# A change to a kernel

A Trainium2 kernel in Tile. Each change is traced through the code before it is run; then its result is given, and at the end why.

## The inputs

From the reference program:

~~~python
D_MODEL = 1024
BATCH = 1
SEQ = 256
DEPTH = 1
SB_HEADS = 8
SB_HEAD_DIM = 64
SB_WIDTH = SB_HEADS * SB_HEAD_DIM
DIFF_HEADS = 4
DIFF_HEAD_DIM = 64
DIFF_V_DIM = 2 * DIFF_HEAD_DIM
DIFF_QK_WIDTH = DIFF_HEADS * 2 * DIFF_HEAD_DIM
DIFF_V_WIDTH = DIFF_HEADS * DIFF_V_DIM
N_BRANCHES = 2
IN_WIDTH = 3 * SB_WIDTH + 2 * DIFF_QK_WIDTH + DIFF_V_WIDTH + N_BRANCHES * D_MODEL
Q_BLOCK = 128
N_EXPERTS = 32
TOP_K = 4
D_EXPERT = D_MODEL
SWIGLU_LIMIT = 7.0
SWIGLU_ALPHA = 1.702
RMS_EPS = 1e-6
N_MOD = 6
kernel_name = 'hybrid_sb_diffattn_moe_block'
_drawn_inputs = setup_inputs
def setup_inputs(seed: int = 0) -> dict:
    key = jax.random.key(seed)
    ks = jax.random.split(key, 24)
    D = D_MODEL
    L = DEPTH
    def nrm(k, shape, std):
        return jax.random.normal(k, shape, jnp.float32) * std
    return {
        'x': nrm(ks[0], (BATCH, SEQ, D), 1.0),
        'c': nrm(ks[1], (BATCH, D), 1.0),
        'w_mod': nrm(ks[2], (L, D, N_MOD * D), 0.5 * D ** -0.5),
        'b_mod': nrm(ks[3], (L, N_MOD * D), 0.01),
        'g_pre_mix': 1.0 + nrm(ks[4], (L, D), 0.05),
        'g_post_mix': 1.0 + nrm(ks[5], (L, D), 0.05),
        'w_in': nrm(ks[6], (L, D, IN_WIDTH), D ** -0.5),
        'lambda_q1': nrm(ks[7], (L, DIFF_HEAD_DIM), 0.1),
        'lambda_k1': nrm(ks[8], (L, DIFF_HEAD_DIM), 0.1),
        'lambda_q2': nrm(ks[9], (L, DIFF_HEAD_DIM), 0.1),
        'lambda_k2': nrm(ks[10], (L, DIFF_HEAD_DIM), 0.1),
        'g_subln': 1.0 + nrm(ks[11], (L, DIFF_V_DIM), 0.05),
        'w_branch_sb': nrm(ks[12], (L, SB_WIDTH, D), SB_WIDTH ** -0.5),
        'w_branch_diff': nrm(ks[13], (L, DIFF_V_WIDTH, D), DIFF_V_WIDTH ** -0.5),
        'w_out': nrm(ks[14], (L, D, D), D ** -0.5),
        'g_pre_ffn': 1.0 + nrm(ks[15], (L, D), 0.05),
        'g_post_ffn': 1.0 + nrm(ks[16], (L, D), 0.05),
        'w_router': nrm(ks[17], (L, D, N_EXPERTS), D ** -0.5),
        'b_router': nrm(ks[18], (L, N_EXPERTS), 0.01),
        'w_gate_up': nrm(ks[19], (L, N_EXPERTS, D, 2 * D_EXPERT), D ** -0.5),
        'b_gate_up': nrm(ks[20], (L, N_EXPERTS, 2 * D_EXPERT), 0.01),
        'w_down': nrm(ks[21], (L, N_EXPERTS, D_EXPERT, D), D_EXPERT ** -0.5),
        'b_down': nrm(ks[22], (L, N_EXPERTS, D), 0.01),
    }
def setup_inputs(seed=0):
    import zlib
    import numpy as np
    out = dict(_drawn_inputs(seed))
    spreads = {}
    factors = {'lambda_k1': 200.0,
     'lambda_q2': 8.0,
     'lambda_k2': 8.0,
     'g_post_ffn': 4.062,
     'b_router': 2.814,
     'b_gate_up': 8.0,
     'b_down': 8.0,
     'lambda_q1': 64.0}
    for name, (base, spread) in spreads.items():
        noise = np.random.default_rng([zlib.crc32(name.encode()), seed]).standard_normal(out[name].shape)
        drawn = base * np.exp(spread * noise) if base else spread * noise
        out[name] = __import__('jax').numpy.asarray(drawn.astype(out[name].dtype))
    for name, factor in factors.items():
        out[name] = (out[name] * factor).astype(out[name].dtype)
    return out
~~~

## The kernel

This version passes the check below. Parts that the changes do not touch are left out, as marked.

~~~python
from contextlib import ExitStack
import concourse.bass as bass
import concourse.tile as tile
from concourse import mybir
from concourse._compat import with_exitstack
FT = mybir.dt.float32
FR = mybir.dt.float32r
I32 = mybir.dt.int32
U32 = mybir.dt.uint32
AF = mybir.ActivationFunctionType
OP = mybir.AluOpType
AX = mybir.AxisListType
PSUM = bass.MemoryType.PSUM
D = 1024
S = 256
NK = D // 128
E = 32
TOPK = 4
EPS = 1e-6
LAM_INIT = 0.2
N_SPLIT = 2
EXP_LN = "natural_log_exp_and_others"
N_LATE = 6
CHUNKS = ((64, 32), (96, 32), (128, 64), (192, 64))
class Slots:
    def __init__(self, nc):
        self.nc = nc
        self.items = []
        self.queue = {}
        self.gone = set()
        self.pools = {}
        self.tiles = {}
        self.parts = {}
        self.halves = {}
        self.issued = 0
    def occupant(self, name, slot):
        self.queue.setdefault(slot, []).append(name)
    def add(self, src, shape, slot, pieces=1):
        self.items.append((src, shape, slot, pieces))
        self.occupant(len(self.items) - 1, slot)
        return len(self.items) - 1
    def ready(self, name, slot):
        q = self.queue[slot]
        at = q.index(name)
        return slot in self.pools and all(o in self.gone for o in q[:at])
    def pump(self):
        while self.issued < len(self.items):
# ... lines 48 to 50 left out
            t = self.pools[slot].tile([128] + list(shape), FT, name=f"w{slot}", tag=f"w{slot}")
# ... lines 52 to 64 left out
    def again(self, i, slot):
        src, shape, _, _ = self.items[i]
        self.tiles[i] = self.pools[slot].tile([128] + list(shape), FT, name=f"w{slot}", tag=f"w{slot}")
        self.nc.sync.dma_start(self.tiles[i], src)
    def data(self, name, slot, shape, dt=FT):
        assert self.ready(name, slot), name
        return self.pools[slot].tile(shape, dt, name=name, tag=f"w{slot}")
    def done(self, *names):
        self.gone.update(names)
        self.pump()
    def get(self, i):
        return self.tiles[i]
@with_exitstack
def hybrid_layer(ctx: ExitStack, tc: tile.TileContext, x, c, w_mod, b_mod, g_pre_mix, g_post_mix,
# ... lines 79 to 82 left out
    mm = nc.tensor.matmul
    W = Slots(nc)
    def rows_of(src, q, n):
        return src[q * n * 128:(q + 1) * n * 128].rearrange("(k p) f -> p k f", p=128)
    def mod_item(g, q, slot, pieces=1):
        c0, width = MODS[g]
        n = 4096 // width
        i_mod.setdefault(g, []).append(W.add(rows_of(w_mod[0, :, c0:c0 + width], q, n), (n, width), slot, pieces))
    def win_item(g, slot, pieces=1):
        i_win.append(W.add(w_in[0, :, g * 512:(g + 1) * 512].rearrange("(k p) f -> p k f", p=128), (8, 512), slot,
                           pieces))
    MODS = {"g": (2048, 1024), "h": (3072, 1024), "s": (4096, 1024), "f": (5120, 1024)}
# ... lines 95 to 120 left out
    def moe_slot():
        return order[(len(W.items) - i_moe) % len(order)]
# ... lines 123 to 129 left out
    early = ctx.enter_context(tc.tile_pool(name="early", bufs=1))
    for slot in range(8):
        W.pools[slot] = early
    keep = ctx.enter_context(tc.tile_pool(name="keep", bufs=1))
    small = ctx.enter_context(tc.tile_pool(name="small", bufs=2))
    nc.scalar.preload_act_table_set(EXP_LN)
    rows = keep.tile([89, 128], FT, name="rows")
    xt = keep.tile([128, 2, D], FT, name="xt")
# ... lines 138 to 148 left out
    ident = keep.tile([128, 128], FT, name="ident")
    nc.gpsimd.memset(ident, 0.0)
    nc.gpsimd.affine_select(out=ident, in_=ident, pattern=[[1, 128]], compare_op=OP.not_equal, fill=1.0,
                            base=0, channel_multiplier=-1)
    ones = keep.tile([128, 128], FT, name="ones")
    nc.vector.memset(ones, 1.0)
    eps = keep.tile([128, 1], FT, name="eps")
    nc.vector.memset(eps, EPS)
    iota = keep.tile([128, S], FT, name="iota")
    nc.gpsimd.iota(iota, pattern=[[1, S]], base=1, channel_multiplier=0, allow_small_or_imprecise_dtypes=True)
    cols = keep.tile([128, 89], FT, name="cols")
    modc = keep.tile([128, 48], FT, name="modc")
    af = keep.tile([128, NK], FT, name="af")
    bcol = keep.tile([128, E * 16], FT, name="bcol")
    br = keep.tile([128, E], FT, name="br")
    nc.gpsimd.dma_start(br, bass.AP(tensor=b_router.tensor, offset=b_router.offset, ap=[[0, 128], [1, E]]))
    ggf = keep.tile([128, NK], FT, name="ggf")
    comb = keep.tile([128, 2, E], FT, name="comb")
    rank = keep.tile([128, 2, E], FT, name="rank")
    cnt = keep.tile([1, 2, E + 1], I32, name="cnt")
    rs = keep.tile([128, 2], FT, name="rs")
    m8 = keep.tile([128, 2, 8], FT, name="m8")
    oh = keep.tile([128, 2, TOPK, E], FT, name="oh")
    msk = keep.tile([128, 2, E], FT, name="msk")
    def col(name, n=NK):
        return cols[:, cuts[name]:cuts[name] + n]
    state_act = {}
    def rstd_of(ssum, n, name, w=1, more=None, out=None):
        r = small.tile([128, w], FT, name=name + "_r") if out is None else out
        bias = eps
        if more is not None:
            bias = small.tile([128, 1], FT, name="rb")
            nc.scalar.activation(bias, more, AF.Identity, bias=eps, scale=1.0 / n)
        nc.scalar.activation(r, ssum, AF.Ln, bias=bias, scale=1.0 / n)
        state_act["exp"] = nc.scalar.activation(r, r, AF.Exp, scale=-0.5)
        return r
    class Mod:
        def __init__(self, g, psp, sbp, mtag, ptag, stag):
            self.g, self.psp, self.sbp, self.ptag, self.stag = g, psp, sbp, ptag, stag
            self.c0, self.width = MODS[g]
            self.w = self.width // 4
            self.ps = psp.tile([128, self.w], FT, name="ps_mod", tag=mtag)
        def step(self, q):
            n = 4096 // self.width
            wt = W.get(i_mod[self.g][q])
            for kk in range(n):
                k = q * n + kk
                for s in range(4):
                    state_act["step"] = mm(self.ps[32 * s:32 * s + 32, :], cact[:, k, :],
                                           wt[:, kk, self.w * s:self.w * (s + 1)],
                                           start=(k == 0), stop=(k == NK - 1), skip_group_check=True)
            W.done(i_mod[self.g][q])
        def spread(self, k):
            wt = W.get(i_mod[self.g][k // 4])[:, k % 4, :]
            if k == 0:
                self.acc = self.sbp.tile([128, self.width], FT, name="mod_acc", tag="macc", bufs=1)
                nc.vector.tensor_scalar(self.acc, wt, sg[:, k:k + 1], None, op0=OP.mult)
            else:
                nc.vector.scalar_tensor_tensor(self.acc, wt, sg[:, k:k + 1], self.acc, op0=OP.mult, op1=OP.add)
            if k % 4 == 3:
                W.done(i_mod[self.g][k // 4])
        def gather_spread(self):
            for s in range(4):
                mm(self.ps[32 * s:32 * s + 32, :], ones[:, :32], self.acc[:, self.w * s:self.w * (s + 1)],
                   start=True, stop=True, skip_group_check=True)
            self.finish()
        def finish(self):
            rw = self.sbp.tile([128, self.w], FT, name="mod_rows", tag=self.stag)
            nc.vector.tensor_copy(rw, self.ps)
            nj = self.w // 128
            pt = self.psp.tile([128, nj, 128], FT, name="ps_modt", tag=self.ptag)
            for j in range(nj):
                state_act["mod"] = nc.tensor.transpose(pt[:, j, :], rw[:, j * 128:(j + 1) * 128], ident)
            m0 = self.c0 // 128
            b0 = cuts["b_mod"] + m0
            nc.vector.tensor_tensor(
                modc[:, m0:m0 + 4 * nj].rearrange("p (s j) -> p s j", j=nj),
                pt[:, :, 0:128:32].rearrange("p j s -> p s j"),
                cols[:, b0:b0 + 4 * nj].rearrange("p (s j) -> p s j", j=nj), op=OP.add)
    def mod(m):
        return modc[:, 8 * m:8 * m + 8]
    def bcast_row(dst, colt, psp, ptag):
        for h in range(2):
            pb = psp.tile([128, 4, 128], FT, name="ps_bc", tag=ptag)
            for j in range(4):
                k = 4 * h + j
                nc.tensor.transpose(pb[:, j, :], colt[:, k:k + 1].to_broadcast([128, 128]), ident)
            nc.vector.tensor_copy(dst[h], pb.rearrange("p a b -> p (a b)"))
    left = ExitStack()
    mq = left.enter_context(tc.tile_pool(name="mixl", bufs=1))
    def close_left():
        left.close()
        W.pools[8] = W.pools[9] = ctx.enter_context(tc.tile_pool(name="late", bufs=1))
        W.pump()
    with tc.tile_pool(name="mix", bufs=1, side="right") as mp, \
            tc.tile_pool(name="work", bufs=3, side="right") as wk, \
            tc.tile_pool(name="psp", bufs=3, space=PSUM) as psp, tc.tile_pool(name="psa", bufs=4, space=PSUM) as psa, \
            tc.tile_pool(name="psm", bufs=1, space=PSUM) as psm:
        def proj_ps(shape, name):
            return psp.tile(shape, FT, name=name, tag="p")
        def att_ps(shape, name):
            return psa.tile(shape, FT, name=name, tag="a")
        def wk3(shape, name, dt=FT):
            return wk.tile(shape, dt, name=name, tag="tc", bufs=3)
        cact = mp.tile([128, NK, 32], FT, name="cact")
        wra = mp.tile([128, NK, E], FT, name="wra")
        cst = mp.tile([128, E], FT, name="cst")
        sumi = mp.tile([128, E], FT, name="sumi")
        nc.vector.tensor_reduce(sumi, ident.rearrange("p (s e) -> p e s", e=E), AX.X, OP.add)
        wr = mp.tile([128, NK, E], FT, name="wr")
        nc.gpsimd.dma_start(wr, w_router[0].rearrange("(k p) e -> p k e", p=128))
        nuinc = mp.tile([128, 128], FT, name="nuinc")
        nc.gpsimd.memset(nuinc, -1.0)
        nc.gpsimd.affine_select(out=nuinc, in_=nuinc, pattern=[[-1, 128]], compare_op=OP.is_ge, fill=0.0,
                                base=0, channel_multiplier=1)
        ustr = mp.tile([128, 128], FT, name="ustr")
        nc.gpsimd.tensor_tensor(ustr, ones, nuinc, op=OP.add)
        nones = mp.tile([128, 128], FT, name="nones")
        nc.vector.memset(nones, -1.0)
        dist = mp.tile([128, 384], FT, name="dist")
        for qb in range(2):
            dq = dist[:, 128 * qb:128 + 256 * qb]
            n = 128 * (qb + 1)
            nc.gpsimd.iota(dq, pattern=[[1, n]], base=-128 * qb, channel_multiplier=-1,
                           allow_small_or_imprecise_dtypes=True)
            nc.gpsimd.affine_select(out=dq, in_=dq, pattern=[[-1, n]], compare_op=OP.is_ge, fill=-1.0e37,
                                    base=128 * qb, channel_multiplier=1)
        lv = mp.tile([128, 4, 64], FT, name="lv")
        for i, src in enumerate((lambda_q1, lambda_k1, lambda_q2, lambda_k2)):
            nc.gpsimd.dma_start(lv[:, i, :], bass.AP(tensor=src.tensor, offset=src.offset, ap=[[0, 128], [1, 64]]))
        y1 = W.data("y1", 6, [128, 2, D])
        for t in range(2):
            ss = small.tile([128, 1], FT, name="ss")
# ... lines 282 to 285 left out
        for k2 in range(4):
            py = att_ps([128, 2, S], "ps_y")
            for a in range(2):
                k = 2 * k2 + a
                for t in range(2):
                    nc.tensor.transpose(py[:, a, t * 128:(t + 1) * 128], y1[:, t, k * 128:(k + 1) * 128], ident)
            pys.append(py)
        W.done("y1")
        pc = psm.tile([128, 128], FT, name="ps_c", tag="m")
        nc.tensor.transpose(pc[:, :89], rows, ident[:89, :89])
        nc.vector.tensor_copy(cols, pc[:, :89])
        sg = mp.tile([128, NK], FT, name="sg")
# ... lines 298 to 300 left out
        nc.vector.tensor_tensor(sg, sg, col("c"), op=OP.mult)
        nc.vector.tensor_copy(cact, sg[:, :, None].to_broadcast([128, NK, 32]))
        am = mp.tile([128, NK], FT, name="am")
        hT = mq.tile([128, 2, NK, S], FR, name="hT", tag="hT")
        def mod_half(g, half):
            m = Mod((g, half), psm, wk, "m", "m", "tc")
            m.step(0)
            m.finish()
        def make_h(half):
            ks = slice(4 * half, 4 * half + 4)
            nc.vector.scalar_tensor_tensor(am[:, ks], mod(1)[:, ks], 1.0, col("g_pre_mix")[:, ks], op0=OP.add,
                                           op1=OP.mult)
            for k in range(4 * half, 4 * half + 4):
                hx = wk3([128, S], "hx")
                nc.scalar.activation(hx, pys[k // 2][:, k % 2, :], AF.Identity, bias=mod(0)[:, k:k + 1],
                                     scale=am[:, k:k + 1])
                nc.vector.tensor_copy(hT[:, 0, k, :], hx)
                state_act["h"] = nc.vector.tensor_tensor(hT[:, 1, k, :], hx, hT[:, 0, k, :].bitcast(FT),
                                                         op=OP.subtract)
        def split(w):
            hi = mq.tile(list(w.shape), FR, name="whi", tag="wh", bufs=N_SPLIT)
            lo = mq.tile(list(w.shape), FR, name="wlo", tag="wl", bufs=N_SPLIT)
            nc.scalar.copy(hi, w)
            nc.vector.tensor_tensor(lo, w, hi.bitcast(FT), op=OP.subtract)
            return hi, lo
        def passes(w_pair, x_pair):
            return ((w_pair[0], x_pair[0]), (w_pair[0], x_pair[1]), (w_pair[1], x_pair[0]))
# ... lines 328 to 351 left out
        def next_quarter():
            split_ahead(N_SPLIT)
            return ready.pop(0)
        banks = {}
        def unit_T(g, q, evac):
# ... lines 357 to 359 left out
            for f in range(4):
# ... lines 361 to 367 left out
                if q == 3 and f % 2 and evac:
                    evac(f - 1, ps)
        def unit_V(g, q, dst):
            if q == 0:
                banks[g] = [proj_ps([128, 512], "ps_v") for _ in range(2)]
            wp = next_quarter()
            for t in range(2):
# ... lines 375 to 380 left out
                if q == 3:
                    nc.scalar.copy(dst[:, t, :], ps)
        def to(dst, scale=None):
            def evac(f0, ps):
                if f0:
                    nc.vector.tensor_scalar(dst[:, f0:f0 + 2, :], ps, scale or 1.0, None, op0=OP.mult)
                else:
                    nc.scalar.activation(dst[:, f0:f0 + 2, :], ps, AF.Copy, scale=scale or 1.0)
            return evac
        data = {}
        def unit(g, q):
# ... lines 392 to 394 left out
            if g == 3 and q == 0:
                df = W.data("df", 5, [128, 3, 4, S])
                data["df"] = (df[:, 0], df[:, 1], df[:, 2].rearrange("p (t a) s -> p t (a s)", t=2))
                yT = W.data("yT", 7, [128, 2, 2, 4, S], FR)
                data["ys"] = (yT[:, 0, 0], yT[:, 0, 1])
                data["yd"] = (yT[:, 1, 0], yT[:, 1, 1])
            if g == 6 and q == 0:
                data["gt"] = W.data("gt", 6, [128, 16, S])
            if g < 6:
                d = data["sb" if g < 3 else "df"][g % 3]
                if g % 3 == 2:
                    unit_V(g, q, d)
                else:
                    unit_T(g, q, to(d, None if g % 3 else 0.125))
            else:
                unit_T(g, q, to(data["gt"][:, 4 * (g - 6):4 * (g - 5), :]))
        sbt = {}
        def diagonal(t):
            dg = t.rearrange("p (a b) -> p a b", b=128)[:, 0:3:2, :]
            nc.gpsimd.affine_select(out=dg, in_=dg, pattern=[[0, 2], [1, 128]], compare_op=OP.is_gt, fill=0.0,
                                    base=0, channel_multiplier=-1)
        def sb_z(hp):
            qs, ks, _ = data["sb"]
            pzs = [att_ps([128, 384], "ps_z") for _ in range(2)]
            for b in range(2):
                for s in range(2):
                    q = qs[64 * s:64 * s + 64, hp, 128 * b:]
                    kk = ks[64 * s:64 * s + 64, hp, 128 * b:128 * b + 128]
                    mm(pzs[s][:, 256 * b:256 + 128 * b], kk, q, start=(b == 0), stop=False, skip_group_check=True)
            rms = []
            for s in range(2):
                ab = wk.tile([128, 384], FT, name="ab", tag="ta", bufs=4)
                nc.scalar.activation(ab, pzs[s], AF.Abs)
                nc.scalar.activation(ab, ab, AF.Exp, scale=-1.0)
                nc.scalar.activation(ab, ab, AF.Ln, bias=1.0)
                rm = wk.tile([128, 384], FT, name="rm", tag="tb", bufs=2)
                nc.vector.scalar_tensor_tensor(rm, pzs[s], 0.0, ab, op0=OP.max, op1=OP.add)
                diagonal(rm)
                rms.append(rm)
            sbt[hp] = (pzs, rms)
        def sb_c(hp):
            pzs, rms = sbt[hp]
            aTs = []
            for pz, rm in zip(pzs, rms):
                mm(pz, nuinc, rm, start=False, stop=False, skip_group_check=True)
                mm(pz[:, 128:256], nones, rm[:, 256:384], start=False, stop=True, skip_group_check=True)
                aT = wk3([128, 384], "aT")
                nc.scalar.activation(aT, pz, AF.Exp)
                diagonal(aT)
                aTs.append(aT)
            sbt[hp] = aTs
        def sb_o(hp):
            aTs = sbt[hp]
            vs = data["sb"][2]
            ys = data["ys"]
            po = att_ps([128, S], "ps_o")
            for b in range(2):
                for s in range(2):
                    h = 2 * hp + s
                    mm(po[64 * s:64 * s + 64, 128 * b:], vs[:, b, h * 64:(h + 1) * 64],
                       aTs[s][:, 256 * b:256 + 128 * b], start=(b == 0), stop=(b == 1), skip_group_check=True)
            nc.scalar.copy(ys[0][:, hp, :], po)
            nc.vector.tensor_tensor(ys[1][:, hp, :], po, ys[0][:, hp, :].bitcast(FT), op=OP.subtract)
            if hp == 3:
                W.done("sb")
        lp = mp.tile([128, 2, 64], FT, name="lp")
        ls = mp.tile([128, 2], FT, name="ls")
        lam = mp.tile([128, 1], FT, name="lam")
        gsub = mp.tile([128, 1], FT, name="gsub")
        def find_lambda():
            with tc.issue_after(state_act["h"].ins):
                nc.vector.tensor_tensor(lp, lv[:, 0:4:2, :], lv[:, 1:4:2, :], op=OP.mult)
            nc.vector.tensor_reduce(ls, lp, AX.X, OP.add)
            nc.scalar.activation(ls, ls, AF.Exp)
            nc.vector.tensor_tensor(lam, ls[:, 0:1], ls[:, 1:2], op=OP.subtract)
            nc.vector.tensor_scalar(lam, lam, LAM_INIT, None, op0=OP.add)
            nc.vector.tensor_scalar(gsub, col("g_subln", 1), 1.0 - LAM_INIT, None, op0=OP.mult)
        dft = {}
        cut = (slice(0, 128), slice(128, 384))
        def df_z(h):
            qd, kd, _ = data["df"]
            slope = 2.0 ** (-2.0 * (h + 1))
            mx = small.tile([128, 2, 2], FT, name="mx")
            sm = small.tile([128, 2, 2], FT, name="sm")
# ... lines 479 to 484 left out
            for s in range(2):
                z = wk.tile([128, 384], FT, name="z", tag="ta", bufs=4)
# ... lines 487 to 500 left out
        def df_o(h):
# ... lines 502 to 506 left out
            wT = wk.tile([128, 384], FT, name="wT", tag="tb", bufs=2)
# ... lines 508 to 511 left out
            mm(po[:, 1, :], wT[:, 128:256], v0, start=True, stop=False, skip_group_check=True)
            mm(po[:, 1, :], wT[:, 256:384], v1, start=False, stop=True, skip_group_check=True)
            od = wk3([128, 2, 128], "od")
            sd = small.tile([128, 2], FT, name="sd")
# ... lines 516 to 521 left out
            if h == 3:
                W.done("df")
        def df_t(h):
            od = dft[h]
            yd = data["yd"]
            pt = att_ps([128, S], "ps_ot")
            for qb in range(2):
                nc.tensor.transpose(pt[:, qb * 128:(qb + 1) * 128], od[:, qb, :], ident)
            nc.scalar.activation(yd[0][:, h, :], pt, AF.Copy, scale=gsub)
            nc.vector.scalar_tensor_tensor(yd[1][:, h, :], pt, gsub, yd[0][:, h, :].bitcast(FT), op0=OP.mult,
                                           op1=OP.subtract)
        mods = {}
        def mod_step(g, k):
            if k == 0:
                mods[g] = Mod(g, psm, wk, "m", "m", "tc")
            mods[g].spread(k)
        def mod_part(g, q):
            if q == 0:
                mods[g] = Mod(g, psm, wk, "m", "m", "tc")
            mods[g].step(q)
            if q == 1:
                mods[g].finish()
        def mod_end(g):
            mods[g].gather_spread()
        def preload_exp_ln():
            nc.scalar.preload_act_table_set(EXP_LN)
        after = {}
        for u, f, *a in ((10, find_lambda), (11, sb_z, 0), (12, sb_z, 1), (13, sb_c, 0), (14, sb_o, 0), (15, sb_c, 1), (16, sb_z, 2),
                         (16, sb_o, 1), (18, sb_c, 2), (18, sb_z, 3), (19, sb_o, 2), (20, sb_c, 3), (22, sb_o, 3),
                         (23, df_z, 0), (25, df_z, 1), (26, df_o, 0), (28, df_t, 0), (28, df_o, 1), (29, df_z, 2),
                         (31, df_t, 1), (31, df_z, 3), (32, df_o, 2), (34, df_o, 3), (35, df_t, 2), (37, df_t, 3)):
            after.setdefault(u, []).append((f, a))
        for g, us, end in zip("ghsf", [range(6,14),range(14,22),range(22,30),range(30,38)], [14,22,30,38]):
            for k, u in enumerate(us):
                after.setdefault(u, []).append((mod_step, (g, k)))
            after.setdefault(end, []).append((mod_end, (g,)))
        before = {0: ((mod_half, "c", 0), (mod_half, "a", 0), (make_h, 0)), 2: ((mod_half, "c", 1),),
                  3: ((mod_half, "a", 1),), 4: ((make_h, 1),)}
        for u in range(40):
            for f, *a in before.get(u, ()):
                f(*a)
            with ExitStack() as stack:
                if u in (2, 3):
                    stack.enter_context(tc.issue_after(state_act["step"].ins))
                unit(*units[u])
            for f, a in after.get(u, []):
                f(*a)
        gt, ys, yd = data["gt"], data["ys"], data["yd"]
        with tc.issue_after(state_act["exp"].ins):
            for h in range(4):
                last = nc.scalar.activation(gt[:, 4 * h:4 * h + 4, :], gt[:, 4 * h:4 * h + 4, :], AF.Sigmoid)
        with tc.issue_after(last.ins):
            preload_exp_ln()
        gtm = [wk.tile([128, 512], FT, name="gtm", tag="ta", bufs=4) for _ in range(2)]
        ggm = mp.tile([128, NK], FT, name="ggm")
        nc.vector.tensor_tensor(ggm, mod(2), col("g_post_mix"), op=OP.mult)
        bcast_row(gtm, ggm, psa, "a")
        nc.vector.scalar_tensor_tensor(af, mod(4), 1.0, col("g_pre_ffn"), op0=OP.add, op1=OP.mult)
        nc.vector.tensor_tensor(wra, wr, af[:, :, None].to_broadcast([128, NK, E]), op=OP.mult)
        pcn = att_ps([128, NK * E], "ps_cn")
        nc.vector.tensor_tensor(wr, wr, mod(3)[:, :, None].to_broadcast([128, NK, E]), op=OP.mult)
        mm(pcn, ones, wr.rearrange("p k e -> p (k e)"), start=True, stop=True)
        nc.vector.tensor_reduce(cst, pcn.rearrange("p (k e) -> p e k", e=E), AX.X, OP.add)
        nc.vector.tensor_tensor(cst, cst, br, op=OP.add)
        bg = wk3([128, 4, 128], "bg")
        nc.gpsimd.dma_start(bg, b_gate_up[0].rearrange("e (f p) -> (e f) p", p=128)
                            .rearrange("(j r) p -> r j p", r=128))
        pb = att_ps([128, 4, 128], "ps_bg")
        for j in range(4):
            nc.tensor.transpose(pb[:, j, :], bg[:, j, :], ident)
        nc.vector.tensor_copy(bcol, pb.rearrange("p a b -> p (a b)"))
        mg = mq.tile([128, 2, NK, S], FR, name="mg", tag="hT")
# ... lines 594 to 612 left out
        pr = psm.tile([128, 2, E], FT, name="ps_r", tag="m")
        def out_unit(k2, h):
            if k2 == 0:
                for t in range(2):
                    pso[t, h] = att_ps([128, 512], "ps_out")
            wp = next_quarter()
            for t in range(2):
                for kk in range(2):
                    k = 2 * k2 + kk
                    for i, (w, a) in enumerate(passes(wp, (0, 1))):
                        mm(pso[t, h], mg[:, a, k, t * 128:(t + 1) * 128], w[:, kk, :],
                           start=(k == 0 and i == 0), stop=(k == NK - 1 and i == 2), skip_group_check=True)
        ss1 = small.tile([128, 2, 2], FT, name="ss1")
        ss2 = small.tile([128, 2, 2], FT, name="ss2")
        def out_half(t, h):
            if h == 0 and t:
                both = wk.tile([128, 2, 512], FT, name="tm2", tag="macc", bufs=1)
                tms[t, 0], tms[t, 1] = both[:, 0, :], both[:, 1, :]
            elif not t:
                tms[t, h] = wk.tile([128, 512], FT, name="tm", tag="ta", bufs=4)
            sq = wk3([128, 512], "sq")
            nc.scalar.activation(sq, pso[t, h], AF.Square, accum_out=ss1[:, h, t:t + 1])
            nc.vector.tensor_tensor(tms[t, h], pso[t, h], gtm[h], op=OP.mult)
        ro = [None, None]
        def new_x(t, h):
            hs = slice(h * 512, (h + 1) * 512)
            nc.vector.scalar_tensor_tensor(xt[:, t, hs], tms[t, h], ro[t], xt[:, t, hs], op0=OP.mult,
                                           op1=OP.add)
            nc.scalar.activation(pso[t, h], xt[:, t, hs], AF.Square, accum_out=ss2[:, h, t:t + 1])
        def route_T(t, h):
            px = proj_ps([128, 4, 128], "ps_x1")
            for j in range(4):
                k = 4 * h + j
                nc.tensor.transpose(px[:, j, :], xt[:, t, k * 128:(k + 1) * 128], ident)
            xTs[t, h] = wk3([128, 4, 128], "xT")
            if h:
                nc.scalar.copy(xTs[t, h], px)
            else:
                nc.vector.tensor_copy(xTs[t, h], px)
        def route_mm(t, h):
            if h == 0:
                pqs[t] = att_ps([128, 128], "ps_q")
            for s in range(4):
                mm(pqs[t][32 * s:32 * s + 32, :], wra[:, 4 * h + s, :], xTs[t, h][:, s, :], start=(h == 0),
                   stop=(h == 1), skip_group_check=True)
        def route_top(t):
# ... lines 659 to 662 left out
            lg = small.tile([128, E], FT, name="lg")
            nc.vector.scalar_tensor_tensor(lg, pl, rs[:, t:t + 1], cst, op0=OP.mult, op1=OP.add)
            ix = small.tile([128, 8], U32, name="ix")
            nc.vector.max(m8[:, t, :], lg)
            nc.vector.max_index(ix, m8[:, t, :], lg)
            ixf = small.tile([128, TOPK], FT, name="ixf")
# ... lines 669 to 672 left out
        def route_rank(t):
            mm(pr[:, t, :], ustr, msk[:, t, :], start=(t == 0), stop=True)
            if t == 0:
                mm(pr[:, 1, :], ones, msk[:, 0, :], start=True, stop=False)
            nc.vector.scalar_tensor_tensor(rank[:, t, :], pr[:, t, :], 1.0, msk[:, t, :], op0=OP.add, op1=OP.mult)
# ... lines 678 to 700 left out
    mk = ctx.enter_context(tc.tile_pool(name="moe", bufs=1, side="right"))
    wk = ctx.enter_context(tc.tile_pool(name="ework", bufs=1, side="right"))
    dram = ctx.enter_context(tc.tile_pool(name="dram", bufs=1, space=bass.MemoryType.DRAM))
    aov = mk.tile([128, 256], FT, name="aov")
    aov_far = dram.tile([128, 1280], FT, name="aov_far")
    rp = mk
    bd = wk.tile([2 * E, 512], FT, name="bd", tag="guo")
    for h in range(2):
        nc.gpsimd.dma_start(bd[h * E:(h + 1) * E, :], b_down[0, :, h * 512:(h + 1) * 512])
    psy = ctx.enter_context(tc.tile_pool(name="psy", bufs=1, space=PSUM))
    pst = ctx.enter_context(tc.tile_pool(name="pst", bufs=2, space=PSUM))
    yps = [[psy.tile([128, 512], FT, name=f"y{t}{h}") for h in range(2)] for t in range(2)]
    def counts_and_weights():
        pn = pst.tile([1, E], FT, name="ps_n", tag="t")
        for t in range(2):
            mm(pn, ones[:, 0:1], msk[:, t, :], start=(t == 0), stop=(t == 1))
        cf = rp.tile([1, E + 2], FT, name="cf")
# ... lines 718 to 723 left out
        pw = rp.tile([128, 2, TOPK], FT, name="pw")
        ng = rp.tile([128, 2], FT, name="ng")
        nc.vector.tensor_scalar(ng, m8[:, :, 0], -1.0, None, op0=OP.mult)
        sm4 = rp.tile([128, 2], FT, name="sm4")
# ... lines 728 to 734 left out
    psg = ctx.enter_context(tc.tile_pool(name="psg", bufs=1, space=PSUM))
    def modulated(dst, src, k):
        if k % 2:
            nc.scalar.activation(dst, src, AF.Identity, bias=bf[:, k:k + 1], scale=af[:, k:k + 1])
        else:
            nc.vector.tensor_scalar(dst, src, af[:, k:k + 1], bf[:, k:k + 1], op0=OP.mult, op1=OP.add)
    def gather(experts, s0, C, tag, between=None):
        n = len(experts)
        p = wk.tile([128, 2, n, C], FT, name="p", tag="p")
        for t in range(2):
            for i, e in enumerate(experts):
                nc.vector.tensor_scalar(p[:, t, i, :], iota[:, s0:s0 + C], rank[:, t, e:e + 1], rs[:, t:t + 1],
                                        op0=OP.is_equal, op1=OP.mult)
        xe = wk.tile([128, NK, n, C], FT, name="xe", tag=tag)
        w = 2 if n * C > 128 or between else 4
        for k0 in range(0, NK, w):
            px = pst.tile([128, w, n * C], FT, name="ps_x", tag="t")
            for j in range(w):
                for t in range(2):
                    mm(px[:, j, :], xt[:, t, (k0 + j) * 128:(k0 + j + 1) * 128],
                       p[:, t].rearrange("p a b -> p (a b)"), start=(t == 0), stop=(t == 1))
            for j in range(w):
                k = k0 + j
                modulated(xe[:, k].rearrange("p a b -> p (a b)"), px[:, j, :], k)
            if between and k0:
                between(xe, range(k0 - w, k0))
        return xe
    def scatter_rows(e, s0, tag, C):
        n = 128 // C
        pw = wk.tile([128, 2, n, C], FT, name="pwt", tag="pwt")
        for t in range(2):
            nc.vector.tensor_scalar(pw[:, t], iota[:, None, s0:s0 + C].to_broadcast([128, n, C]),
                                    rank[:, t, e:e + 1], comb[:, t, e:e + 1], op0=OP.is_equal, op1=OP.mult)
        pp = pst.tile([128, S], FT, name="ps_s", tag="t")
        for t in range(2):
            nc.tensor.transpose(pp[:, t * 128:(t + 1) * 128], pw[:, t].rearrange("p a b -> p (a b)"), ident)
        st = wk.tile([128, S], FT, name="st_e", tag=tag)
        nc.scalar.copy(st, pp)
        return st
    def up_mm(e, C, xe, release=False, pg=None, ks=range(NK)):
        n = 128 // C
        nb = 4 // n
        if pg is None:
            pg = psg.tile([128, nb, 512], FT, name="ps_g", tag="g")
        for k in ks:
            wt = W.get(i_gu[e][k // 2])
            for b in range(nb):
                for s in range(n):
                    c0 = s * nb * 512 + b * 512
                    mm(pg[s * C:(s + 1) * C, b, :], xe[:, k, :], wt[:, k % 2, c0:c0 + 512],
                       start=(k == 0), stop=(k == NK - 1), skip_group_check=True)
            if release and k % 2:
                W.done(i_gu[e][k // 2])
        return pg
    def up_out(pg, b, tag, bufs):
        gu = wk.tile([128, 512], FT, name="gu", tag=tag, bufs=bufs)
        if b % 2:
            nc.vector.tensor_copy(gu, pg[:, b, :])
        else:
            nc.scalar.copy(gu, pg[:, b, :])
        return gu
    def up_act(e, C, b, gu, act):
        pt = pst.tile([128, 4, 128], FT, name="ps_t", tag="t")
        for j in range(4):
            nc.tensor.transpose(pt[:, j, :], gu[:, j * 128:(j + 1) * 128], ident)
        gate = wk.tile([128, 4, 64], FT, name="gate", tag="gate")
        up = wk.tile([128, 4, 64], FT, name="up", tag="up")
        sig = act[:, 4 * b:4 * b + 4, :]
        for m, dst in enumerate((gate, up)):
            b0 = e * 16 + 8 * m
            if C == 64:
                nc.vector.tensor_tensor(dst, pt[:, :, 64 * m:64 * m + 64],
                                        bcol[:, b0 + 4 * b:b0 + 4 * b + 4, None].to_broadcast([128, 4, 64]),
                                        op=OP.add)
            else:
                bias = bcol[:, b0:b0 + 8].rearrange("p (s j) -> p j s", j=4)
                nc.vector.tensor_tensor(dst.rearrange("p j (s c) -> p j s c", c=C),
                                        pt[:, :, 64 * m:64 * m + 64].rearrange("p j (s c) -> p j s c", c=C),
                                        bias[:, :, :, None].to_broadcast([128, 4, 2, C]), op=OP.add)
        nc.vector.tensor_scalar(gate, gate, 7.0, None, op0=OP.min)
        nc.scalar.activation(sig, gate, AF.Sigmoid, scale=1.702)
        nc.vector.tensor_scalar(up, up, 7.0, -7.0, op0=OP.min, op1=OP.max)
        nc.vector.scalar_tensor_tensor(up, up, 1.0, gate, op0=OP.add, op1=OP.mult)
        nc.vector.tensor_tensor(sig, sig, up, op=OP.mult)
    def down_32(e, act, tag):
        pd = pst.tile([128, 512], FT, name="ps_d", tag="t")
        for k in range(NK):
            wt = W.get(i_dn[e][k // 4])
            a = act[:, k % 4, (k // 4) * 32:(k // 4) * 32 + 32]
            for h in range(2):
                c0 = 64 * h + 32 * (k % 2)
                mm(pd[c0:c0 + 32, :], a, wt[:, k % 4, h * 512:(h + 1) * 512], start=(k < 2), stop=(k >= NK - 2),
                   skip_group_check=True)
        dn = wk.tile([128, 512], FT, name="dn", tag=tag)
        nc.vector.tensor_copy(dn, pd)
        return dn
    def down_mm(e, C, act, first=0, release=False):
        nj = C // 8
        pd = pst.tile([128, 512], FT, name="ps_d", tag="t")
        for k in range(NK):
            wt = W.get(i_dn[e][k // 4])
            a = act[:, k % nj, (k // nj) * C:(k // nj) * C + C]
            for h in range(2):
                p0 = 64 * (h ^ first)
                mm(pd[p0:p0 + C, :], a, wt[:, k % 4, h * 512:(h + 1) * 512],
                   start=(k == 0), stop=(k == NK - 1), skip_group_check=True)
            if release and k % 4 == 3:
                W.done(i_dn[e][k // 4])
        return pd
    def down_64(e, act):
        dn = wk.tile([128, 512], FT, name="dn", tag="guo")
        nc.vector.tensor_copy(dn, down_mm(e, 64, act))
        return dn
    def down(e, release=False):
        pd = down_mm(e, 64, acts[e], e % 2, release)
        if e % 2 == 0:
            dns[e // 2] = wk.tile([128, 2, 512], FT, name="dn2", tag="dn")
        for h in range(2):
            rows = slice(64 * (h ^ (e % 2)), 64 * (h ^ (e % 2)) + 64)
            if h:
                state_act["down"] = nc.scalar.copy(dns[e // 2][rows, h, :], pd[rows, :])
            else:
                nc.vector.tensor_copy(dns[e // 2][rows, h, :], pd[rows, :])
    def scatter_pair(e):
        pw = wk.tile([128, 2, 3, 64], FT, name="pw2", tag="pwt")
        for t in range(2):
            for i in range(3):
                nc.vector.tensor_scalar(pw[:, t, i], iota[:, 0:64], rank[:, t, e + i % 2:e + i % 2 + 1],
                                        comb[:, t, e + i % 2:e + i % 2 + 1], op0=OP.is_equal, op1=OP.mult)
        pp = pst.tile([128, 2, S], FT, name="ps_s", tag="t")
        for h in range(2):
            for t in range(2):
                nc.tensor.transpose(pp[:, h, t * 128:(t + 1) * 128],
                                    pw[:, t, h:h + 2].rearrange("p a b -> p (a b)"), ident)
        sts[e // 2] = wk.tile([128, 2, S], FT, name="st2", tag="st_e")
        nc.scalar.copy(sts[e // 2], pp)
    def add_pair(p, first=False):
        for t in range(2):
            for h in range(2):
                mm(yps[t][h], sts[p][:, h, t * 128:(t + 1) * 128], dns[p][:, h, :],
                   start=first, stop=False, skip_group_check=True)
    def more_scatter(e, i, a):
        s0, C = CHUNKS[i]
        st = scatter_rows(e, s0, "so", C)
        scatter(down_64(e, a) if C == 64 else down_32(e, a, "guo"), st)
    def scatter(dn, st):
        for t in range(2):
            for h in range(2):
                mm(yps[t][h], st[64 * h:64 * h + 64, t * 128:(t + 1) * 128], dn[64 * h:64 * h + 64, :],
                   start=False, stop=False, skip_group_check=True)
    def scatter_bias():
        c2 = wk.tile([128, 2, 2, E], FT, name="c2", tag="pwt")
        nc.vector.tensor_copy(c2, comb[:, :, None, :].to_broadcast([128, 2, 2, E]))
        pct = pst.tile([2 * E, S], FT, name="ps_ct", tag="t")
        for t in range(2):
            nc.tensor.transpose(pct[:, t * 128:(t + 1) * 128], c2[:, t].rearrange("p a e -> p (a e)"), ident)
        ct = wk.tile([2 * E, S], FT, name="ct", tag="so")
        nc.vector.tensor_copy(ct, pct)
        for t in range(2):
            for h in range(2):
                mm(yps[t][h], ct[h * E:(h + 1) * E, t * 128:(t + 1) * 128], bd[h * E:(h + 1) * E, :], start=False,
                   stop=False, skip_group_check=True)
    def chunk_act(i, write):
        s0, C = CHUNKS[i]
        if i == 0:
            return aov.rearrange("p (j m) -> p j m", m=64), None
        a = wk.tile([128, C // 8, 64], FT, name="ao", tag="xo")
        far = aov_far[:, (s0 - 96) * 8:(s0 - 96 + C) * 8].rearrange("p (j m) -> p j m", m=64)
        if not write:
            nc.scalar.dma_start(a, far)
        return a, far
    def more_down(e, i, count):
        s0, C = CHUNKS[i]
        with tc.If(count > s0):
            more_scatter(e, i, chunk_act(i, False)[0])
            if i + 1 < len(CHUNKS):
                more_down(e, i + 1, count)
    def more_up(e, i, count):
        s0, C = CHUNKS[i]
        with tc.If(count > s0):
            xo = gather([e], s0, C, "xo")[:, :, 0, :] if i else pairs[e // 2][:, :, e % 2, 64:96]
            pg = up_mm(e, C, xo)
            a, far = chunk_act(i, True)
            for b in range(C // 32):
                up_act(e, C, b, up_out(pg, b, "guo", 1), a)
            if far is not None:
                nc.scalar.dma_start(far, a)
            if i + 1 < len(CHUNKS):
                more_up(e, i + 1, count)
    def all_more(e, i, count):
        s0, C = CHUNKS[i]
        with tc.If(count > s0):
            if i == 0:
                for q in range(4):
                    W.again(i_gu[e][q], redo_slots[q])
                for q in range(2):
                    W.again(i_dn[e][q], redo_slots[4 + q])
            pg = up_mm(e, C, gather([e], s0, C, "xo")[:, :, 0, :])
            a = wk.tile([128, C // 8, 64], FT, name="ao", tag="xo")
            for b in range(C // 32):
                up_act(e, C, b, up_out(pg, b, "guo", 1), a)
            more_scatter(e, i, a)
            if i + 1 < len(CHUNKS):
                all_more(e, i + 1, count)
    def load_count(i, j):
        return nc.values_load(cnt[0:1, i, j:j + 1], min_val=0, max_val=S)
    redo_slots = [W.items[k][2] for k in i_gu[E - 1] + i_dn[E - 3]]
    pairs, gus, acts, sts, dns = {}, {}, {}, {}, {}
    def gather_pair(j):
        pairs[j // 2] = gather([j, j + 1], 0, 64 if j < N_LATE else 96, "xe")
    def activate(j):
        acts[j] = wk.tile([128, 8, 64], FT, name="act", tag="act", bufs=2)
        for b in range(2):
            up_act(j, 64, b, gus[j][b], acts[j])
    for j in range(E):
        if j % 2 and j >= 3:
            add_pair((j - 3) // 2, j == 3)
        if j == 3:
            scatter_bias()
        if j == 0:
            pg = psg.tile([128, 2, 512], FT, name="ps_g", tag="g")
            pairs[0] = gather([0, 1], 0, 64, "xe", lambda xe, ks: up_mm(0, 64, xe[:, :, 0, :], True, pg, ks))
        elif j % 2 == 0:
            gather_pair(j)
        if j:
            activate(j - 1)
        if j == E - 1:
            scatter_pair(j - 1)
        xe = pairs[j // 2][:, :, j % 2, 0:64]
        pg = up_mm(j, 64, xe, j < N_LATE) if j else up_mm(0, 64, xe, True, pg, range(NK - 2, NK))
        gus[j] = [up_out(pg, b, "gu", 2) for b in range(2)]
        if j == 0:
            counts_and_weights()
# ... lines 968 to 977 left out
        if 0 < j < E - 1:
            down(j - 1, True)
    with tc.If(load_count(1, E) > 64):
        for e in range(N_LATE):
            all_more(e, 0, load_count(0, e))
    activate(E - 1)
    down(E - 2)
    gtp = psg.tile([128, 2, 512], FT, name="gtp", tag="g")
    for k in range(NK):
        nc.tensor.transpose(gtp[:, k // 4, k % 4 * 128:(k % 4 + 1) * 128], ggf[:, k:k + 1].to_broadcast([128, 128]),
                            ident)
    gtf = wk.tile([128, 2, 512], FT, name="gtf", tag="xe")
    nc.scalar.copy(gtf, gtp)
    with tc.issue_after(state_act["down"].ins):
        nc.scalar.preload_act_table_set(EXP_LN)
    down(E - 1)
    add_pair((E - 1) // 2)
    for t in range(2):
        ss = small.tile([128, 2], FT, name="sso")
        tmp, sq = (W.pools[i].tile([128, 2, 512], FT, name="fin", tag=f"w{i}") for i in redo_slots[2 * t:2 * t + 2])
        for h in range(2):
            nc.scalar.activation(sq[:, h, :], yps[t][h], AF.Square, accum_out=ss[:, h:h + 1])
            nc.vector.tensor_tensor(tmp[:, h, :], yps[t][h], gtf[:, h, :], op=OP.mult)
        r = rstd_of(ss[:, 1:2], D, "rz", more=ss[:, 0:1])
        for h in range(2):
            hs = slice(h * 512, (h + 1) * 512)
            nc.vector.scalar_tensor_tensor(tmp[:, h, :], tmp[:, h, :], r, xt[:, t, hs], op0=OP.mult, op1=OP.add)
            eng = nc.sync if h else nc.scalar
            eng.dma_start(out[0, t * 128:(t + 1) * 128, hs], tmp[:, h, :])
_INS = ['x', 'c', 'w_mod', 'b_mod', 'g_pre_mix', 'g_post_mix', 'w_in', 'lambda_q1', 'lambda_k1', 'lambda_q2',
        'lambda_k2', 'g_subln', 'w_branch_sb', 'w_branch_diff', 'w_out', 'g_pre_ffn', 'g_post_ffn', 'w_router',
        'b_router', 'w_gate_up', 'b_gate_up', 'w_down', 'b_down']
_OUTS = [((1, S, D), 'float32')]
def kernel(**inputs):
# ... lines 1012 to 1015 left out
    from concourse.bass_utils import run_bass_kernel_spmd as _run
    nc = _bacc.Bacc("TRN2", target_bir_lowering=False, num_devices=1)
    arrays, args = {}, []
    for name in _INS:
        a = _np.ascontiguousarray(inputs[name])
        arrays[f"in_{name}_dram"] = a
        args.append(nc.dram_tensor(f"in_{name}_dram", a.shape, _mybir.dt.from_np(a.dtype), kind="ExternalInput").ap())
    for i, (shape, dtype) in enumerate(_OUTS):
        dt = _mybir.dt.from_np(_np.dtype(dtype))
        args.append(nc.dram_tensor(f"out_{i}_dram", shape, dt, kind="ExternalOutput").ap())
# ... lines 1026 to 1031 left out
~~~

## The check

Each version is built for the chip and then run in the instruction-level simulator with its race detector on. The run must end, and the outputs must be finite and agree with the reference within bounds. A version can fail by a data race, a semaphore race, a deadlock, NaN or inf, wrong values, a read of memory that it has not written, or a refusal by the build. The simulator fills memory that was never written with NaN and refuses most reads of bytes that still belong to an earlier tile. Tile gives a tile its slot at its first write; tiles of one tag take their slots in the order in which the code first writes them, while other ready work may be reordered; a deadlock over slots is found when the kernel is built.

## Change 1, to the kernel above

~~~diff
--- before.py
+++ after.py
@@ -257,14 +257,16 @@
         nc.vector.tensor_reduce(sumi, ident.rearrange("p (s e) -> p e s", e=E), AX.X, OP.add)
         wr = mp.tile([128, NK, E], FT, name="wr")
         nc.gpsimd.dma_start(wr, w_router[0].rearrange("(k p) e -> p k e", p=128))
-        nuinc = mp.tile([128, 128], FT, name="nuinc")
-        nc.gpsimd.memset(nuinc, -1.0)
-        nc.gpsimd.affine_select(out=nuinc, in_=nuinc, pattern=[[-1, 128]], compare_op=OP.is_ge, fill=0.0,
+        nmask = mp.tile([128, 128], FT, name="nmask")
+        nc.gpsimd.memset(nmask, -1.0)
+        nc.gpsimd.affine_select(out=nmask, in_=nmask, pattern=[[-1, 128]], compare_op=OP.is_ge, fill=0.0,
                                 base=0, channel_multiplier=1)
         ustr = mp.tile([128, 128], FT, name="ustr")
-        nc.gpsimd.tensor_tensor(ustr, ones, nuinc, op=OP.add)
-        nones = mp.tile([128, 128], FT, name="nones")
-        nc.vector.memset(nones, -1.0)
+        nc.gpsimd.tensor_tensor(ustr, ones, nmask, op=OP.add)
+        nuinc = mp.tile([128, 128], FR, name="nuinc")
+        nc.gpsimd.tensor_copy(nuinc, nmask)
+        nones = mp.tile([128, 128], FR, name="nones")
+        nc.gpsimd.tensor_scalar(nones, ones, -1.0, None, op0=OP.mult)
         dist = mp.tile([128, 384], FT, name="dist")
         for qb in range(2):
             dq = dist[:, 128 * qb:128 + 256 * qb]
@@ -430,14 +432,19 @@
                 rm = wk.tile([128, 384], FT, name="rm", tag="tb", bufs=2)
                 nc.vector.scalar_tensor_tensor(rm, pzs[s], 0.0, ab, op0=OP.max, op1=OP.add)
                 diagonal(rm)
-                rms.append(rm)
+                pair = [wk.tile([128, 384], FR, name="rs", tag=f"rs{i}", bufs=2) for i in range(2)]
+                nc.gpsimd.tensor_copy(pair[0], rm)
+                nc.gpsimd.tensor_tensor(pair[1], rm, pair[0].bitcast(FT), op=OP.subtract)
+                rms.append(pair)
             sbt[hp] = (pzs, rms)
         def sb_c(hp):
             pzs, rms = sbt[hp]
             aTs = []
             for pz, rm in zip(pzs, rms):
-                mm(pz, nuinc, rm, start=False, stop=False, skip_group_check=True)
-                mm(pz[:, 128:256], nones, rm[:, 256:384], start=False, stop=True, skip_group_check=True)
+                for r in rm:
+                    mm(pz, nuinc, r, start=False, stop=False, skip_group_check=True)
+                mm(pz[:, 128:256], nones, rm[0][:, 256:384], start=False, stop=False, skip_group_check=True)
+                mm(pz[:, 128:256], nones, rm[1][:, 256:384], start=False, stop=True, skip_group_check=True)
                 aT = wk3([128, 384], "aT")
                 nc.scalar.activation(aT, pz, AF.Exp)
                 diagonal(aT)
@@ -546,12 +553,9 @@
         def preload_exp_ln():
             nc.scalar.preload_act_table_set(EXP_LN)
         after = {}
-        for u, f, *a in ((10, find_lambda), (11, sb_z, 0), (12, sb_z, 1), (13, sb_c, 0), (14, sb_o, 0), (15, sb_c, 1), (16, sb_z, 2),
-                         (16, sb_o, 1), (18, sb_c, 2), (18, sb_z, 3), (19, sb_o, 2), (20, sb_c, 3), (22, sb_o, 3),
-                         (23, df_z, 0), (25, df_z, 1), (26, df_o, 0), (28, df_t, 0), (28, df_o, 1), (29, df_z, 2),
-                         (31, df_t, 1), (31, df_z, 3), (32, df_o, 2), (34, df_o, 3), (35, df_t, 2), (37, df_t, 3)):
+        for u, f, *a in ((10, find_lambda), (11, sb_z, 0), (12, sb_z, 1), (12, sb_c, 0), (14, sb_o, 0), (15, sb_c, 1), (16, sb_z, 2), (16, sb_o, 1), (18, sb_c, 2), (19, sb_z, 3), (19, sb_o, 2), (20, sb_c, 3), (21, sb_o, 3), (23, df_z, 0), (25, df_z, 1), (26, df_o, 0), (28, df_t, 0), (28, df_o, 1), (30, df_z, 2), (31, df_t, 1), (31, df_z, 3), (31, df_o, 2), (34, df_o, 3), (35, df_t, 2), (37, df_t, 3)):
             after.setdefault(u, []).append((f, a))
-        for g, us, end in zip("ghsf", [range(6,14),range(14,22),range(22,30),range(30,38)], [14,22,30,38]):
+        for g, us, end in zip("ghsf", [[6, 7, 8, 9, 10, 11, 12, 13], [14, 15, 16, 17, 18, 19, 21, 21], [21, 22, 23, 24, 25, 26, 27, 28], [31, 31, 33, 34, 35, 36, 36, 37]], [14, 21, 30, 37]):
             for k, u in enumerate(us):
                 after.setdefault(u, []).append((mod_step, (g, k)))
             after.setdefault(end, []).append((mod_end, (g,)))
~~~

### Trace

1. The hunks, in order.
- Hunk 1: the triangular mask is built as `nmask` (FT). `nuinc` and `nones` become FR tiles in `mp`, written on GpSimd by `tensor_copy` from `nmask` and by `tensor_scalar` from `ones`. One more [128,128] tile, 512 B per partition.
- Hunk 2: `sb_z` splits each `rm` on GpSimd into a hi/lo pair of FR tiles, in the new tags `rs0` and `rs1` of `wk`, `bufs=2`, [128,384]. `sb_c` issues four FR matmuls per `pz` (tag "a") in place of two FT ones.
- Hunk 3: `sb_c 0` moves 13→12, `sb_z 3` 18→19, `sb_o 3` 22→21, `df_z 2` 29→30, `df_o 2` 32→31. The `mod_step` units and `mod_end` points change (tags "macc", "m", "tc").

2. Hunk 1, writers before readers. `nmask` is memset and selected before `ustr` and `nuinc` read it. `ones` is written by `nc.vector.memset(ones, 1.0)` before `nones` reads it. All operands are in SBUF, which GpSimd may touch. The values 0 and -1 are exact in any rounding. The GpSimd chain on `nmask` is data-dependent on one tile, so Tile places the waits. Whether GpSimd may write float32r, the Trainium skill does not say; that stays an open build question.

3. Life of a pair slot. `rs0` has 2 slots. `sb_z(hp)` loops `for s in range(2)`, so one call takes both slots. The last readers are `mm(pz, nuinc, r, ...)` and the `nones` matmuls in `sb_c(hp)`. The slots come back only after `sb_c(hp)`. Code order: unit 11 `sb_z 0`, unit 12 `sb_z 1`, then `sb_c 0`. So the pairs of `sb_z 1` (third and fourth tiles of `rs0`) are written in the code before the readers of the first two. Question: does `sb_c 0` need anything that waits behind those writes?

4. What `sb_c 0` needs, per s.
- Matmuls: `pzs0[s]` and `pair0[s]`, both present, plus `nuinc` and `nones`. No new tile.
- `aT = wk3(...)`: a "tc" slot of 3, written by `activation(aT, pz, AF.Exp)`.
- `diagonal(aT)` on GpSimd: different tag from the blocked pair copy, so it is ready work that may be reordered ahead.
The pair slots are released by the matmuls alone. PSUM tag "a" has 4 slots: `pzs0` ×2 and `pzs1` ×2 fill all four at unit 12, once the four `py` tiles are consumed by `make_h(0)` at unit 0 and `make_h(1)` at unit 4. No further "a" tile is needed before `sb_c 0` ends. `sb_o 0` takes `po` after `pzs0` is released by the `Exp` reads. The pair writes of `sb_z 1` wait for those matmuls and then proceed; no cycle forms here.

5. Tag "tb", 2 slots. `rm0[s]` is now last read by the pair subtract, so it is released inside `sb_z 0`. `rm1[0..1]` take both slots and hold them until `pair1` is written, which follows the matmuls of `sb_c 0`. The next "tb" writers are `rm2` at unit 16, and later `wT` in `df_o`. `pair2` at unit 16 waits for `sb_c 1` (15), `pair3` at 19 for `sb_c 2` (18); both precede them in the code. These chains are acyclic.

6. Tag "a" through the later units. Unit 14: `po0`, with `pzs1` holding 2 → 3 live. Unit 15 frees `pzs1`. Unit 16: `pzs2` ×2, then `po1` → at most 4 with `po0`, which is evacuated at once. Unit 18 frees `pzs2`. Unit 19: `pzs3` ×2, `po2`. Unit 20 frees `pzs3`; unit 21 `po3`. Never a fifth long-lived tile.

7. Tag "tc", 3 slots. `aT0` ×2 live from unit 12 to 14. At unit 14 `sb_o 0` precedes `mod_end g`, whose `rw` takes a slot briefly. `aT1` ×2 live 15–16, `aT2` 18–19, `aT3` 20–21. At unit 21 `sb_o 3` comes first, then `rw` of h. In the diff part: `od0` lives 26–28, `od1` 28–31, `rw` of s at 30. At unit 31 the order is `df_t 1`, `df_z 3`, `df_o 2`, so `od1` is released and `od2` lives 31–35, `od3` 34–37, `rw` of f at 37 after `df_t 3`. At most two `od` plus one short tile. The rest of `df_z` and `df_o` is left out, so further "tc", "ta" and "a" tiles there cannot be counted.

8. Accumulation in `pz`. `pz` is [128,384] fp32, 1536 B, one bank. In `sb_z`, b=0 writes columns 0:256 with `start=True`, b=1 writes 256:384 with `start=False`. The Trainium skill, "PSUM — Partial Sum Buffer", states that the first matmul clears the bank's written bits and a later one overwrites where the bit is clear and sets it. All 384 columns are then set, so the four new matmuls add hi and lo: `nuinc`·(hi+lo) over 0:384 and `nones`·(hi+lo)[256:384] into 128:256. The sum equals the earlier one up to the rounding of lo. Outputs start at partition 0, 128 wide, with even column counts 384 and 128. Both operands are FR. `pair[1] = rm - pair[0].bitcast(FT)` reads bytes written one line earlier, and the masked diagonal zeros stay zero.

9. The `mod_step` lists. The loop appends the steps of g, then its end, group by group. Unit 21 holds: `sb_o 3`, h step 6, h step 7, `mod_end h`, s step 0. So `gather_spread` of h reads `acc` before s step 0 writes a new "macc" tile (bufs=1), and `ps_mod` and `ps_modt` of h use "m" before the `ps_mod` of s is first written at unit 30. Unit 30: `df_z 2`, `mod_end s`. Unit 31: f steps 0 and 1. Unit 36: f steps 5 and 6. Unit 37: step 7, then `mod_end f`. Each list has 8 entries, k runs 0..7 in order, and `mod(2..4)` are read only after unit 39.

10. Weight availability. `W.get(i_mod[g][k // 4])` raises a `KeyError` in tracing if `pump` has not issued the item. Moved earlier: s steps by one unit (item 0 at 21 instead of 22, item 1 at 25 instead of 26). `W.done("sb")` moves to 21 and runs before s step 0, and the done of h's second item also runs before it. Moved later: f item 0 done at 34 instead of 33; f item 1 first read at 35. s item 1 is done at 28, earlier. The item order, slots and `pump` are left out, so this cannot be settled from printed lines.

11. Space. Added: `rs0` 2×1536 B, `rs1` 2×1536 B, `nmask` 512 B: 6144 + 512 = 6656 B per partition on the right side. The kernel holds eight 16 KiB slots in `early` (131072 B). `mixl` holds `hT` 16384 B plus split buffers whose shape is left out; a [128,2,512] quarter as in `out_unit` gives 4×4096 = 16384 B. `keep`: `xt` 8192, `rows`/`ident`/`ones` 1536, `iota` 1024, `bcol` 2048, `oh` 1024, the rest about 2000, near 15800 B. `work`: ta 4×2048, tb 2×1536, tc 3×2048, macc 4096 = 21504 B. `mix`: `cact`, `wra`, `wr`, `lv` 4096, `dist` 1536, three masks 1536, `lp` 512, `cst`/`sumi` 256, small ones about 250 = 8190 B. `small`: about 1000 B. Total before: about 210330 B. After: about 216990 B. The Trainium skill, "SBUF — State Buffer", gives about 208 KiB usable (212992 B) once the descriptor scratch is reserved. The old total lies 2.6 KiB under that figure, the new one about 4000 B over. Omitted tiles only add.

12. Weighing. Slot order, accumulation flags and first writes close. The space sum fits the passing version narrowly and exceeds the usable size by about 4 KiB after the change; this is met at build, on every schedule, though it rests on an inferred split size. The GpSimd float32r writes and the earlier `W.get` are lesser build risks. The forecast is a refusal for lack of SBUF space.

Verdict before the run: the build refuses it (chance of passing: 24 in 100).

### Result

The version was refused by the build.

~~~text
ValueError: Not enough space for pool "work" with 27 kb per partition, max_allocated=0 in MemoryType.SB. There was 22.875 kb per partition left
  Pool allocated at kernel.py:244
  line 1031, in kernel: hybrid_layer(tc, *args)
~~~

## Trying a fix

Step 11 found this fault. Pool "work" is its 21504 B plus `rs0` and `rs1`, 6144 B: 27 kb. The pool had 22.875 kb left, after `nmask` took 512 B of "mix". The shortage is 4.125 kb. The two new tags set it off; slots of "ta" and "tb" can carry the pairs.

~~~diff
--- before.py
+++ after.py
@@ -430,8 +430,8 @@
                 nc.scalar.activation(ab, ab, AF.Exp, scale=-1.0)
                 nc.scalar.activation(ab, ab, AF.Ln, bias=1.0)
-                rm = wk.tile([128, 384], FT, name="rm", tag="tb", bufs=2)
+                rm = wk.tile([128, 384], FT, name="rm", tag="ta", bufs=4)
                 nc.vector.scalar_tensor_tensor(rm, pzs[s], 0.0, ab, op0=OP.max, op1=OP.add)
                 diagonal(rm)
-                pair = [wk.tile([128, 384], FR, name="rs", tag=f"rs{i}", bufs=2) for i in range(2)]
+                pair = [wk.tile([128, 384], FR, name="rs", tag=tg, bufs=nb) for tg, nb in (("ta", 4), ("tb", 2))]
                 nc.gpsimd.tensor_copy(pair[0], rm)
                 nc.gpsimd.tensor_tensor(pair[1], rm, pair[0].bitcast(FT), op=OP.subtract)
~~~

"work" returns to 21 kb against 22.875 kb. Two high halves stay in "ta" until `sb_c`, beside at most `ab` and `rm`; two low halves fill "tb". At unit 12 the low halves of `sb_z 1` wait for the matmuls of `sb_c 0`, which need no "ta" or "tb" slot, so no cycle forms. Remaining risks are a slot order through left-out lines and float32r written by GpSimd; both weigh less than the closed shortage. Chance of passing: 80 in 100.

The patched version passed the check.

The run confirms that pool "work" fits and that the GpSimd float32r writes and the new schedule pass; the patched version was not run on a chip. The patch cures the fault and keeps the split. "Two high halves" is false: `sb_z 1` can put a third in "ta" beside `rm`, so its second `ab` waits for `sb_c 0`, an overlap given up. A third "tb" slot, 1536 B, would also fit.

## Why change 1 failed

The rule comes from the message: a pool is refused when its tags, each its largest padded tile times `bufs`, exceed the room that the pools already open leave. Before the change `work` had no pair tags, and its 21 KiB fitted. Returning the 512 B of `nmask` alone would still leave 3712 B missing, so the pairs decide the case.

On a chip. The build refuses this version, so no program exists and nothing reaches a chip.

The trace in hindsight. The forecast was right, and by the true cause. Step 11 decided it, although it rested on a guessed split shape, a rough `small` and an assumed limit; its "about 4000 B over" compares with the exact 4224 B. The patched version keeps the GpSimd float32r writes, the order of the units and the `mod_step` lists, so its pass settles the build question of step 2 and the `W.get` doubt of step 10, and bears out the slot orders of steps 6, 7 and 9. The separate tags `rs0` and `rs1` of steps 3 to 5 are not run; the pairs ran in "ta" and "tb" instead.

To carry over. When a change adds a tag to a pool, raises a tag's `bufs` or enlarges its largest tile, recompute the pool's total as the sum over its tags of the largest tile's bytes per partition, padded to 32 B in SBUF and to whole banks in PSUM, times `bufs`. Compare it with the room that the pools open at that time leave, and count what the change adds to those pools too.
